# A change to a kernel

A Trainium2 kernel in raw Bass. Each change is traced through the code before it is run; then its result is given, and at the end why.

## The inputs

From the reference program:

~~~python
D_MODEL = 1024
BATCH = 1
SEQ = 256
DEPTH = 1
M_HEADS = 4
M_HEAD_DIM = 128
M_WIDTH = M_HEADS * M_HEAD_DIM
M_CONV = 4
M_CHUNK = 64
A_HEADS = 8
A_HEAD_DIM = 64
A_WIDTH = A_HEADS * A_HEAD_DIM
MOBA_BLOCK = 256
MOBA_TOPK = 3
Q_BLOCK = 64
ROPE_THETA = 10000.0
D_FF = ((8 * D_MODEL + 3 * 256 - 1) // (3 * 256)) * 256
N_MOD = 6
IN_SPLITS = (M_WIDTH, M_WIDTH, M_WIDTH, M_WIDTH, M_HEADS, M_HEADS, A_WIDTH, A_WIDTH, A_WIDTH, D_MODEL, D_MODEL)
D_IN = 4 * M_WIDTH + 2 * M_HEADS + 3 * A_WIDTH + 2 * D_MODEL
F_GATE_OFFSET = 4 * M_WIDTH + M_HEADS
RMS_EPS = 1e-6
DEPTH_2 = 2
N_MEM = 256
EPS = 1e-6
A_WIDTH_2 = 512
CONV_WIDTH = 3
POOL_WINDOWS = (2, 4, 8, 16)
POOL_GROUP = 128
B_WIDTH = 512
C_HEADS = 8
C_LATENT = 128
C_HEAD_DIM = 64
IDX_HEADS = 8
IDX_DIM = 64
DSA_TOPK_MAX = 256
Q_BLOCK_2 = 128
REL_BUCKETS = 32
REL_MAX_DIST = 128
D_HEADS = 4
D_KEY = 128
D_VAL = 128
CHUNK = 64
X_HEADS = 4
X_HEAD_DIM = 256
N_KEYS = 128
N_EXPERTS = 16384
PEER_HEADS = 8
PEER_TOPK = 16
def setup_inputs(seed=0):
    out = dict(first_inputs(seed))
    for name, value in second_inputs(seed + 1).items():
        if name != "x":
            out[name + "_2"] = value
    return out
def setup_inputs(seed=0):
    import zlib
    import numpy as np
    out = dict(_drawn_inputs(seed))
    spreads = {}
    factors = {'norm1_g': 7.333,
     'norm2_g': 4.44,
     'conv_b': 8.0,
     'm_norm_g': 7.896,
     'even_pool_scale_2': 3.864,
     'odd_kv_norm_2': 8.0,
     'odd_hg_norm_2': 8.0,
     'mem_norm_2': 8.0,
     'xattn_norm_2': 8.0,
     'peer_norm_2': 5.382,
     'final_norm_2': 2.826}
    for name, (base, spread) in spreads.items():
        noise = np.random.default_rng([zlib.crc32(name.encode()), seed]).standard_normal(out[name].shape)
        drawn = base * np.exp(spread * noise) if base else spread * noise
        out[name] = jnp.asarray(drawn.astype(out[name].dtype))
    for name, factor in factors.items():
        out[name] = (out[name] * factor).astype(out[name].dtype)
    return out
~~~

## The kernel

This version passes the check below. Parts that the changes do not touch are left out, as marked.

~~~python
from contextlib import ExitStack
import numpy as np
import concourse.bass as bass
from concourse import mybir
ALU = mybir.AluOpType
ACT = mybir.ActivationFunctionType
AXX = mybir.AxisListType.X
F32 = mybir.dt.float32
U32 = mybir.dt.uint32
I32 = mybir.dt.int32
F32R = mybir.dt.float32r
P = 128
S = 256
# ... lines 14 to 19 left out
REMOVED = -3e38
# ... lines 21 to 24 left out
CH, CR, CDH = 8, 128, 64
# ... lines 26 to 30 left out
PH, NK, PK = 8, 128, 16
SEL = PH * PK
# ... lines 33 to 41 left out
CHAINS = [(l, t) for l in range(2) for t in range(2)]
# ... lines 43 to 68 left out
    def add(self, stage, n=1, taker="vector", marks=None, hold=False):
# ... lines 70 to 93 left out
    def before(self, stage, i=0):
# ... lines 95 to 100 left out
def place_of(slot, size):
    h = head_of(slot)
    return h // 2, slice(h % 2 * size, (h % 2 + 1) * size)
# ... lines 104 to 176 left out
def make_plan():
# ... lines 178 to 224 left out
    for c in (2, 3):
        chain(p, c, CHAINS[c][1])
# ... lines 227 to 254 left out
def build(nc, io):
# ... lines 256 to 261 left out
    with ExitStack() as ctx:
        def sb(name, shape, dt=F32):
            return ctx.enter_context(nc.sbuf_tensor(name, shape, dt))
        def sem(name):
            return ctx.enter_context(nc.semaphore(name))
        X = sb("X", [P, NT, D])
# ... lines 268 to 283 left out
        arena = sb("arena", [P, 24576])
        banks = ctx.enter_context(nc.psum_tensor("banks", [P, 8, 512], F32))
        bias_scratch = nc.dram_tensor("bias_scratch", [8, 2 * S], F32).ap()
        def area(at, *shape):
            n = int(np.prod(shape))
            v = arena[:, at:at + n]
            if len(shape) == 1:
                return v
            names = "abc"[:len(shape)]
            return v.rearrange(f"p ({' '.join(names)}) -> p {' '.join(names)}", **dict(zip(names[1:], shape[1:])))
        def stat(at, *shape):
            n = int(np.prod(shape))
            v = st[:, at:at + n]
            if len(shape) == 1:
                return v
            names = "abc"[:len(shape)]
            return v.rearrange(f"p ({' '.join(names)}) -> p {' '.join(names)}", **dict(zip(names[1:], shape[1:])))
# ... lines 301 to 344 left out
        p_top = area(24448, PH, PK)
        p_eid = sb("p_eid", [P, NT, SEL], U32)
        p_idx = sb("p_idx", [P, 4, PK], U32)
        p_pos = sb("p_pos", [P, 2, PK], U32)
        p_bits = sb("p_bits", [P, 2, 2 * PK], U32)
        p_cand = sb("p_cand", [P, 2 * PK * PK])
        p_ab = sb("p_ab", [P, 2, 2 * PK])
        p_i12 = sb("p_i12", [P, 2, 2 * PK])
        lists = named_cols(small, SMALL, "pool_w").rearrange("p (a b k) -> p a b k", a=2, k=PK)
        p_v16, p_i16 = lists[:, 0], lists[:, 1]
        p_keys = [area(3712, 16, NK), area(7696, 16, NK)]
        p_work = [area(9856, 512), area(12816, 512)]
# ... lines 357 to 361 left out
        j_s = [[area(at, 4, NK) for at in (5760, 6272, 6784, 7296)], [area(at, 4, NK) for at in (10368, 10880, 13440, 13952)]]
        x_qT, x_PT, x_probs = area(9744, 8, P), area(10768, 4, NT, P), area(11792, 2, 512)
        p_qT, p_s = area(13840, 4, P), [area(at, 4, NK) for at in (9744, 10256, 10768, 16400)]
# ... lines 365 to 406 left out
        def S_(name):
            if name not in named:
                named[name] = sem(name)
            return named[name]
        class Steps:
# ... lines 412 to 418 left out
            def overlap(self, ins):
                n = self.count[id(self.own)] = self.count.get(id(self.own), 0) + 1
                ins.then_inc(self.own, 1)
                if n > 1:
                    self.eng.wait_ge(self.own, n - 1)
# ... lines 424 to 434 left out
        def after(eng, stage, i=0):
# ... lines 436 to 457 left out
        def parts_before(n):
            return PARTS * split.index(n)
# ... lines 460 to 472 left out
        def norms_at(c, n):
            return NT * 5 + norms_by_chain.index((c, n)) + 1
        block = ctx.enter_context(nc.Block())
        @block.sync
        def _(sp):
            def row(dst, name, at=0, n=None):
                a, w = ROWS[name]
                n = n or w
                return sp.dma_start(dst, io["rows"][0:1, a + at:a + at + n].to_broadcast([P, n]))
# ... lines 482 to 487 left out
            def load_masks(c):
                sp.wait_ge(pe_filled, plan.mark(f"p_s3.{c - 1}"))
                sp.wait_ge(S_("lists_ready"), PH)
                sp.dma_start(h_mask.rearrange("p a b -> p (a b)"), io["masks"]).then_inc(S_("masks_in"), 16)
            def tables(stage, i):
# ... lines 493 to 495 left out
                elif (stage, i) == ("x_k1", 1):
                    next_gain(0, norms_at(1, 5))
                    next_gain(1, norms_at(1, 6))
                elif stage == "o_ik.2":
                    sp.wait_ge(S_("lists_ready"), PH)
# ... lines 501 to 503 left out
                elif stage in ("o_hi.2", "o_hi.3"):
                    load_masks(int(stage[-1]))
                elif stage == "o_hq.2":
                    next_gain(2, norms_at(2, 7))
                elif stage == "o_hf.3":
                    next_gain(4, norms_at(2, 9))
                elif i == 0 and stage in ("o_ql.2", "o_ql.3"):
# ... lines 511 to 513 left out
                    src = bass.AP(tensor=bias_scratch.tensor, offset=P * (1 - c % 2), ap=[[1, P], [2 * S, 8], [1, S]])
                    sp.dma_start(hankel.rearrange("p (h s) -> p h s", h=8), src).then_inc(S_("hankel_in"), 16)
                elif i == 0 and stage in ("x_o.2", "x_o.3"):
# ... lines 517 to 523 left out
                elif i == 0 and stage == "o_out.3":
# ... lines 525 to 545 left out
        def _(po):
            def row(dst, name, at=0, n=None):
                a, w = ROWS[name]
                n = n or w
                return po.dma_start(dst, io["rows"][0:1, a + at:a + at + n].to_broadcast([P, n]))
            po.dma_start(rel_sb[:], io["rel_bias"]).then_inc(S_("rel_in"), 16)
            po.dma_start(onehot, io["onehot"]).then_inc(S_("onehot_in"), 16)
            po.dma_start(pos_i[:], io["pos"]).then_inc(S_("pos_in"), 16)
            po.wait_ge(S_("h0T_split"), 2)
            po.dma_start(small[:], io["small"]).then_inc(S_("small_in"), 16)
            row(b_rows, "gate_b", 0, 8 + 5 * BLK).then_inc(S_("b_rows_in"), 16)
            after(po, "bias_rows")
            po.dma_start(bias_scratch, rb_sb).then_inc(S_("scratch_written"), 16)
# ... lines 559 to 562 left out
            po.wait_ge(S_("lo_made"), SPLIT_RING)
            def low(stage, i=None, begin=0, end=PARTS):
                first = tile_no[stage]
                count = sum(st == stage for st, _ in tiles) if i is None else 1
                for n in range(first + (i or 0), first + (i or 0) + count):
                    skipped = SPLIT_RING if n == tile_no["z_qk"] else begin
                    assert parts_before(n) + skipped == lows[0]
                    for part in range(skipped, end):
                        slot = lows[0] % SPLIT_RING
                        lows[0] += 1
                        po.wait_ge(S_("hi_made"), lows[0])
                        po.tensor_tensor(W_lo[:, slot, :], W[:, (PARTS * n + part) % RAW_RING, :],
                                         W_hi[:, slot, :].bitcast(F32), ALU.subtract).then_inc(S_("lo_made"), 1)
            low("z_qk")
            low("z_n")
            def load_sums(first, end):
                for q in range(first, end):
                    i, part = q // PARTS, q % PARTS
                    if q >= SPLIT_RING:
                        po.wait_ge(S_("ada_summed"), 2 * PARTS + q - SPLIT_RING + 1)
                    po.dma_start(sum_in[:, q % SPLIT_RING, :], io["sums"][i][:, part * PW:(part + 1) * PW])\
                        .then_inc(S_(f"sum_landed{q % SPLIT_RING}"), 16)
            po.wait_ge(pe_filled, plan.mark("z_n", 9))
            load_sums(0, sum(PARTS_IN_M))
            po.wait_ge(S_("m_row_free"), 1)
            row(m_row, "m_norm").then_inc(S_("m_row_in"), 16)
            def load_gain(n):
                po.wait_ge(S_("h_ready"), NT * (n - 1))
# ... lines 591 to 593 left out
            po.wait_ge(pe_filled, plan.mark("ada9"))
            low("w_out", 0)
            po.wait_ge(pe_filled, plan.mark("merge1", 3))
            po.dma_start(mem_in, io["mem"].rearrange("b (t p) d -> p (b t) d", p=P)).then_inc(S_("mem_in"), 16)
            low("w_out", 1)
            po.wait_ge(S_("h_ready"), 2 * NT)
            low("ff_u0")
            load_gain(3)
            for i in range(1, NF // 2):
                low(f"ff_u{i}")
                if i == 5:
                    load_gain(4)
            low("down")
            po.wait_ge(pe_filled, plan.mark("down", 3))
            po.dma_start(e_mat.rearrange("p a b -> p (a b)"), io["pool_mat"]).then_inc(S_("mat_in"), 16)
            lows[0] += 2 * PARTS + 2
            po.wait_ge(S_("lo_made"), lows[0])
            low("x_v0a", 0, 2)
            low("x_v0b")
            load_gain(5)
            low("e_pv")
            load_gain(6)
            low("e_u")
            low("e_c")
            low("e_b")
            low("x_q")
# ... lines 620 to 626 stand in the diff
                    elif n >= RING:
                        po.wait_ge(rows_done, n - RING + 1 - added(n - RING + 1))
                    po.indirect_dma_start(rows[slot], None, io[f"uv{l}"],
                                          bass.IndirectOffsetOnAxis(ap=p_eid[:, t, j:j + 1], axis=0))\
                        .then_inc(row_landed[slot], 16)
        @block.tensor
        def _(pe):
            def claim(stage, i=0):
                b = plan.before(stage, i)
                if b:
                    pe.wait_ge(took[b[0]], b[1])
                return banks[:, plan.bank(stage, i), :]
            def busy(stage, n):
                bank = claim(stage)
                at, width = CONST["causal"]
                for _ in range(n):
                    pe.matmul(bank, ident, const[:, at:at + width], start=True, stop=True)
            def raw(n, part):
                return wait_landed(pe, n, part).rearrange("p (k n) -> p k n", k=2)
            def product(n, fills, act, one=None, ready=None):
                if one in (None, 0):
                    banks_ = [claim(stage, i) for stage, i, _ in fills]
                else:
                    banks_ = [banks[:, plan.bank(stage, i), :] for stage, i, _ in fills]
# ... lines 651 to 674 left out
            def cols_at(c, n):
                return slice(c, c + n)
# ... lines 677 to 701 left out
            def two_blocks(stage, i, c):
                return (stage, i, [(cols_at(b * S, S), cols_at(c + b * P, P), slice(0, S), True) for b in range(2)])
# ... lines 704 to 707 left out
            def natural(stage, n_tiles, act=None, first=None, at=0, ready=None):
                first = tile_no[stage] if first is None else first
                for n in range(n_tiles):
                    product(first + n, [(stage, at + 2 * n + t, [(slice(0, BLK), slice(0, BLK), cols_at(t * P, P), False)])
# ... lines 712 to 736 left out
            def weighted(stage, i, t, heads, PT, values, width, n_keys, last, slot=lambda h: h):
                after(pe, last)
                bank = claim(stage, i)
                for j, h in enumerate(heads):
                    for s in range(n_keys(t)):
                        mm = pe.matmul(bank[:, j * width:(j + 1) * width], PT[:, slot(h), s, t * P:(t + 1) * P],
                                       values(h, s),
# ... lines 744 to 788 left out
            wide = [(slice(0, BLK), slice(0, BLK), False)]
# ... lines 790 to 805 left out
            def gate(i):
                n, t = tile_no[f"gate{i // 2 * 2 + 1}"], i % 2
                bank = claim(f"gate{i}")
                for part in range(PARTS):
# ... lines 810 to 815 left out
                    elif t:
# ... lines 817 to 887 left out
            for p in range(2):
                bank = claim(f"m_g{p}")
                for h in range(2):
                    for t in range(NT):
                        g = gcol[:, t, 2 * p + h:2 * p + h + 1]
                        mm = pe.transpose(bank[:, h * S + t * P:h * S + (t + 1) * P], g.to_broadcast([P, P]), ident)
# ... lines 894 to 972 left out
            fills = [("x_v0b", t, [(slice(0, BLK), slice(0, BLK), cols_at(t * P, P), False)]) for t in range(NT)]
# ... lines 974 to 1002 left out
            for n in range(2):
                fills = [("e_out", 2 * n + t, [(slice(0, BLK), slice(0, BLK), cols_at(t * P, P), False)]) for t in range(NT)]
# ... lines 1005 to 1008 left out
            def odd(c, t):
                kt = t + 1
                turn_norm(c, 7, t)
                dense(f"o_ik.{c}", 0, [(slice(0, P + 8), slice(0, P + 8), False), (cols_at(S, P), cols_at(P + 8, P), True)])
# ... lines 1013 to 1049 left out
                for hd in range(HH):
                    d = slice(hd * P, (hd + 1) * P)
# ... lines 1052 to 1288 left out
        def _(act):
# ... lines 1290 to 1308 left out
            def high_S(src, b):
                act.activation(HT_hi[:, b:b + src.shape[1], :], src, ACT.Copy).then_inc(S_("hT_hi"), 1)
# ... lines 1311 to 1329 left out
            def leave(name, u, p, t, PT, n_keys):
                bank = filled(act, f"{name}_t{u}")
                kt = n_keys(t)
                src = bank.rearrange("p (h s t) -> p h s t", h=2, s=NT)[:, :, 0:kt, :]
# ... lines 1334 to 1355 left out
            def top_exp(c, n):
                w = p_g[:, CHAINS[c][1], 2 * PK * n:2 * PK * (n + 1)]
                act.wait_ge(S_("top_ready"), (PH // 2) * c + n + 1)
# ... lines 1359 to 1370 left out
            def take(out, stage, i=0, cut=None, scale=None):
                bank = filled(act, stage, i)
                src = bank if cut is None else bank[:, cut]
                if len(out.shape) == 3:
                    src = src.rearrange("p (a b) -> p a b", a=out.shape[1])
# ... lines 1376 to 1495 left out
            def odd(c, t):
# ... lines 1497 to 1529 left out
                act.wait_ge(S_("lists_ready"), (PH // 2) * c - t)
# ... lines 1531 to 1541 left out
                for u in range(4):
# ... lines 1543 to 1545 left out
                    src = bank.rearrange("p (h s) -> p h s", h=2)[:, :, 0:kt * P]
# ... lines 1547 to 1562 left out
                for u in range(4):
                    bank = filled(act, f"o{c}_t{u}")
                    src = bank.rearrange("p (h s t) -> p h s t", h=2, s=NT)[:, :, 0:kt, :]
# ... lines 1566 to 1607 left out
            def cross_turned(c, p, out):
                bank = filled(act, f"x_t.{c}", p)
                src = bank.rearrange("p (h s t) -> p h s t", h=2, s=NT)
# ... lines 1611 to 1691 left out
        def _(v):
            step = Steps(v, "vector_step", "vector")
            def tt(out, a, b, op, signal=None):
                step(v.tensor_tensor(out, a, b, op), signal)
            def ts(out, a, s1, op0, s2=None, op1=None, signal=None):
                step(v.tensor_scalar(out, a, s1, s2, op0, op1) if op1 else v.tensor_scalar(out, a, s1, None, op0), signal)
            def stt(out, a, s, b, op0, op1, signal=None, accum=None):
                step(v.scalar_tensor_tensor(out=out, in0=a, scalar=s, in1=b, op0=op0, op1=op1, accum_out=accum), signal)
# ... lines 1700 to 1743 left out
            def split_T(stage, halved=True):
                for i in range(4):
# ... lines 1746 to 1750 left out
                    step.free(v.tensor_tensor(HT_lo[p], bank, HT_hi[p].bitcast(F32), ALU.subtract), stage, i, wait=(i == 3))
            def split_S(src, b, signal):
                p = (slice(None), slice(b, b + src.shape[1]))
                splits[0] += 1
                v.wait_ge(S_("hT_hi"), splits[0])
                step(v.tensor_tensor(HT_lo[p], src, HT_hi[p].bitcast(F32), ALU.subtract), signal)
# ... lines 1757 to 1762 left out
            def softmax_max(name, units, mask, scale, between={}, parts={}):
                for u, (p, t) in enumerate(units):
# ... lines 1765 to 1770 left out
                    else:
                        ins = v.tensor_tensor(out, bank, mask(t).unsqueeze(1).to_broadcast([P, 2, S]), ALU.add)
                    step.free(ins, f"{name}_s{u}")
                    step(v.tensor_reduce(stat(616, 2), out, AXX, ALU.max))
# ... lines 1775 to 1783 left out
            def take_weighted(stage, i, out, sums, width, ready=None):
                n = out.shape[-1] // width
                bank = filled(v, stage, i)
                r = stat(640 - 8, n)
                if len(sums.shape) == 4:
                    r = r.rearrange("p (a b c) -> p a b c", b=2, c=2)
                step(v.reciprocal(r, sums))
                step.free(v.tensor_tensor(out.rearrange("p (h d) -> p h d", h=n), bank.rearrange("p (h d) -> p h d", h=n),
                                          stat(640 - 8, n).unsqueeze(2).to_broadcast([P, n, width]), ALU.mult), stage, i)
            def head_norm(x, heads, squares, tmp, t):
                tt(tmp, x, x, ALU.mult)
                step(v.tensor_reduce(squares[:, t, :], tmp.rearrange("p (h d) -> p h d", h=heads), AXX, ALU.add))
# ... lines 1796 to 1806 left out
            def sum_ada(i):
                acc = ada_sum[:, 2 * i + 1, :]
                for k in range(KD):
# ... lines 1810 to 1813 left out
                    else:
                        stt(acc, w[:, k % 2, :], stat(620 + k, 1), acc, ALU.mult, ALU.add, "ada_summed" if k % 2 else None)
# ... lines 1816 to 1826 left out
            tt(stat(448, 2 * KD), stat(448, 2 * KD), named_cols(cols, COLS, "mod1_b"), ALU.add)
            stt(scale, scale, 1.0, named_cols(cols, COLS, "norm1"), ALU.add, ALU.mult)
            def modulated(i):
                g, t = i // 2, i % 2
                bank = filled(v, "T0", i)
                for j in range(4):
# ... lines 1833 to 1835 left out
                    if j < 3:
                        step.overlap(ins)
                    else:
                        step.free(ins, "T0", i)
            def split_h0(i):
                g, t = i // 2, i % 2
                p = (slice(None), slice(4 * g, 4 * g + 4), slice(t * P, (t + 1) * P))
                splits[0] += 1
                v.wait_ge(S_("hT_hi"), splits[0])
                step(v.tensor_tensor(HT_lo[p], h0T[p], HT_hi[p].bitcast(F32), ALU.subtract), "h0T_split")
            def first_low(part):
                v.wait_ge(S_("hi_made"), part + 1)
                step(v.tensor_tensor(W_lo[:, part, :], W[:, (PARTS * tile_no["z_qk"] + part) % RAW_RING, :],
                                     W_hi[:, part, :].bitcast(F32), ALU.subtract), "lo_made")
# ... lines 1850 to 1870 left out
            def sum_parts(count):
                for q in range(summed[0], summed[0] + count):
# ... lines 1873 to 1878 left out
                    else:
                        stt(acc, w[:, 0, :], stat(620 + 2 * part, 1), acc, ALU.mult, ALU.add)
                    stt(acc, w[:, 1, :], stat(621 + 2 * part, 1), acc, ALU.mult, ALU.add, "ada_summed")
# ... lines 1882 to 1892 left out
            step.free(v.tensor_tensor(gates, bank[:, 0:16].rearrange("p (t g) -> p t g", t=NT),
                                      b_rows[:, 0:8].unsqueeze(1).to_broadcast([P, NT, 8]), ALU.add), "z_gate")
            absf = stat(32, NT, 4)
            stt(absf, gates[:, :, 4:8], -1.0, gates[:, :, 4:8], ALU.mult, ALU.max, "absf_ready")
            cw, cb = named_cols(cols, COLS, "conv_w"), named_cols(cols, COLS, "conv_b")
            for b0 in range(0, 8, 2):
                for j in range(4):
                    for b in (b0, b0 + 1):
                        if j == 0:
                            step.overlap(v.tensor_scalar(qkT[:, b, :], qk_raw[:, b, 0:S], cw[:, b:b + 1], cb[:, b:b + 1],
                                                         ALU.mult, ALU.add))
                        else:
                            step.overlap(v.scalar_tensor_tensor(
# ... lines 1906 to 1917 left out
            ts(turns, turns, 12582912.0, ALU.subtract)
            for c in TWO_PI:
                stt(ang, turns, -c, ang, ALU.mult, ALU.add)
            ts(sc[:, 0, :, :], ang, 3.1415925, ALU.min, -3.1415925, ALU.max)
            stt(ang, ang, -1.0, ang, ALU.mult, ALU.max)
            ts(sc[:, 1, :, :], ang, -1.0, ALU.mult, float(np.float32(np.pi / 2)), ALU.add, signal="angle_ready")
            def rotate():
                v.wait_ge(S_("sincos_ready"), 1)
                for t in range(NT):
                    x = Z[:, t, AQ:AQ + 2 * AW].rearrange("p (h a d) -> p h a d", a=2, d=32)
                    tmp = [rope_t[:, j, :].rearrange("p (h d) -> p h d", d=32) for j in range(4)]
                    sin, cos = (sc[:, j, t, :].unsqueeze(1).to_broadcast([P, 16, 32]) for j in range(2))
                    x1, x2 = x[:, :, 0, :], x[:, :, 1, :]
                    for j, (a, b) in enumerate(((x1, cos), (x2, sin), (x2, cos), (x1, sin))):
                        tt(tmp[j], a, b, ALU.mult)
                    tt(x1, tmp[0], tmp[1], ALU.subtract)
                    tt(x2, tmp[2], tmp[3], ALU.add, "rope_done" if t else None)
# ... lines 1935 to 1944 left out
            stt(lf, gates[:, :, 4:8], 0.0, absf, ALU.min, ALU.subtract, "logf_ready")
            bank = filled(v, "m_cum")
            step.free(v.tensor_copy(cum, bank[:, 0:8].rearrange("p (t g) -> p t g", t=NT)), "m_cum")
            tt(gcol, gates[:, :, 0:4], cum, ALU.subtract, "g_ready")
# ... lines 1949 to 1955 left out
            def m_log(u):
                p, t = m_units[u]
                w = scrA[:, u % 2, :].rearrange("p (h s) -> p h s", h=2)
                tt(w, g_row[:, p, :].rearrange("p (h s) -> p h s", h=2),
                   causal[:, t, :].unsqueeze(1).to_broadcast([P, 2, S]), ALU.add)
                step(v.tensor_reduce(stat(616, 2), w, AXX, ALU.max))
# ... lines 1962 to 1964 left out
            for u, (p, t) in enumerate(m_units):
# ... lines 1966 to 1971 left out
                for h in range(2):
                    c = slice(h * S, (h + 1) * S)
                    ins = v.scalar_tensor_tensor(out=probs[:, u % 2, c], in0=bank[:, c], scalar=MDH ** -0.5,
# ... lines 1975 to 1990 left out
            tt(floor, cum, negM, ALU.subtract, "m_stab_ready")
            stt(den, den, -1.0, den, ALU.mult, ALU.max)
            v.wait_ge(S_("m_floor_ready"), 1)
            tt(den, den, floor, ALU.max)
# ... lines 1995 to 1997 left out
            for t in range(NT):
                bank = filled(v, "m_pv", t)
                step.free(v.tensor_tensor(hm[:, t, :].rearrange("p (h d) -> p h d", h=MH),
                                          bank.rearrange("p (h d) -> p h d", h=MH),
                                          den[:, t, :].unsqueeze(2).to_broadcast([P, MH, MDH]), ALU.mult), "m_pv", t)
# ... lines 2003 to 2006 left out
            for t in range(NT):
                x = hm[:, t, :]
                tt(x.rearrange("p (h d) -> p h d", h=MH), x.rearrange("p (h d) -> p h d", h=MH),
                   stat(104, NT, 4)[:, t, :].unsqueeze(2).to_broadcast([P, MH, MDH]), ALU.mult)
                tt(x, x, m_row, ALU.mult)
                tt(Z[:, t, MO:MO + MW], x, Z[:, t, MO:MO + MW], ALU.mult)
# ... lines 2013 to 2022 left out
            sum_parts(PARTS * len(SUMMED) - sum(PARTS_IN_M) - sum(PARTS_IN_A.values()))
            step(v.tensor_copy(c_rep, stat(620, 8).unsqueeze(2).to_broadcast([P, KD, P])), "c_ready")
            for c in range(2):
                v.wait_ge(S_("gate_ready"), c + 1)
                for t in range(NT):
# ... lines 2028 to 2032 left out
                    tt(h, sg[:, 4 * c + t, :], sg[:, 4 * c + 2 + t, :], ALU.add, "merged_ready")
# ... lines 2034 to 2037 left out
            stt(mod[:, 4, :], mod[:, 4, :], 1.0, gain_of(1), ALU.add, ALU.mult)
# ... lines 2039 to 2053 left out
            def low(stage, part, i=0):
# ... lines 2055 to 2057 left out
                step(v.tensor_tensor(W_lo[:, q % SPLIT_RING, :], W[:, (PARTS * n + part) % RAW_RING, :],
                                     W_hi[:, q % SPLIT_RING, :].bitcast(F32), ALU.subtract), "lo_made")
# ... lines 2060 to 2083 left out
            for i in range(2):
                b = slice(2 * i, 2 * i + 2)
                step.free(v.tensor_tensor(e_cu[:, b, 2:], filled(v, "e_c", i).rearrange("p (b t) -> p b t", b=2), e_u[:, b, :],
                                          ALU.mult), "e_c", i)
            for b in range(4):
                y = e_y[:, b, :]
                ts(y, e_cu[:, b, 0:S], ec[:, b:b + 1], ALU.mult)
                for j in (1, 2):
                    stt(y, e_cu[:, b, j:j + S], ec[:, 4 * j + b:4 * j + b + 1], y, ALU.mult, ALU.add)
# ... lines 2093 to 2102 left out
            for i in range(2):
                b = slice(2 * i, 2 * i + 2)
# ... lines 2105 to 2110 left out
            def dots(g):
                c = at[0]
                l, t = CHAINS[c]
# ... lines 2114 to 2120 left out
                e = slice(g * GROUP, (g + 1) * GROUP)
                a = p_act[:, e]
                step.overlap(v.scalar_tensor_tensor(out=p_half[:, e], in0=a, scalar=0.5, in1=p_g[:, t, e], op0=ALU.mult,
                                                    op1=ALU.mult))
                stt(p_poly[:, e], a, 0.044715, a, ALU.mult, ALU.mult)
                stt(p_poly[:, e], p_poly[:, e], 1.0, a, ALU.add, ALU.mult, "dots_ready")
                if g and on_vector(row_of(c, g * GROUP - 1)[0]):
# ... lines 2128 to 2130 left out
                    stt(X[:, t, :], rows[slot][:, D:2 * D], p_w[:, j:j + 1], X[:, t, :], ALU.mult, ALU.add, "row_added")
                work = p_work[CHAINS[min(c + 1, 3)][0]]
                if g - 3 in HEADS_AT[c]:
                    top_gates(*HEADS_AT[c][g - 3])
                if g - 1 in HEADS_AT[c]:
                    top_keys(*HEADS_AT[c][g - 1], work)
                if g in LISTS_AT[c]:
                    top_lists(*LISTS_AT[c][g])
                if g + 1 in HEADS_AT[c]:
                    top_heads(*HEADS_AT[c][g + 1], work)
# ... lines 2141 to 2151 left out
            def add_rows(c):
                t = CHAINS[c][1]
# ... lines 2154 to 2157 left out
            def norm1(c, n, t, signal="h_ready"):
# ... lines 2159 to 2166 left out
                stt(H[:, t, :], X[:, t, :], stat(608 + t, 1), g, ALU.mult, ALU.mult, signal)
# ... lines 2168 to 2170 left out
            def odd(c, t):
# ... lines 2172 to 2176 left out
                stt(h_tmp[:, 0, :], o_c[:, t, 0:P], 1.0, o_c[:, t, 0:P], ALU.mult, ALU.mult, accum=stat(288, 1))
                rstd(stat(288, 1), stat(290, 1), CR)
                v.wait_ge(S_("odd_in"), 48)
                stt(o_c[:, t, 0:P], o_c[:, t, 0:P], stat(290, 1), kv_row, ALU.mult, ALU.mult, "ckv_ready")
                top = h_x.rearrange("p a b -> p (a b)")
                if c == 2:
                    tt(top, lb_row[:, 0, :], lb_row[:, 1, :], ALU.max)
                    tt(lb_row[:, 0, :], lb_row[:, 0, :], top, ALU.subtract)
                    tt(lb_row[:, 1, :], lb_row[:, 1, :], top, ALU.subtract, "lb_diff")
                feed(2)
                if c == 2:
                    v.wait_ge(S_("lb_exp"), 1)
                    tt(top, lb_row[:, 0, :], lb_row[:, 1, :], ALU.add)
                    step(v.reciprocal(top, top))
                    tt(lb_row[:, 0, :], lb_row[:, 0, :], top, ALU.mult)
# ... lines 2192 to 2194 left out
                tt(h_f, h_f, lb_row[:, 1, :], ALU.mult)
                tt(h_f, h_f, lb_row[:, 0, :], ALU.add)
# ... lines 2197 to 2203 left out
                def scores(n):
                    bank = filled(v, f"h_s{n}.{c}").rearrange("p (h t) -> p h t", h=HH)
                    m = h_mask[:, 2 * n + 1, :].unsqueeze(1).to_broadcast([P, HH, P])
                    step.free(v.tensor_tensor(h_sc if n == 1 else h_tmp, bank, m, ALU.mult), f"h_s{n}.{c}")
                    if n > 1:
                        tt(h_sc, h_sc, h_tmp, ALU.add)
                for n in range(len(LEVELS)):
                    after(v, f"h_d{n}.{c}")
                    if n == 0 and t == 0:
                        tt(h_K0, h_kT, h_E[0], ALU.mult, "level_ready")
                    elif n == 0:
                        tt(h_E[0], h_qT, h_E[0], ALU.mult, "level_ready")
                    else:
                        tt(h_KE[n % 2], h_kT, h_E[n % 3], ALU.mult)
                        tt(h_E[n % 3], h_qT, h_E[n % 3], ALU.mult, "level_ready")
# ... lines 2219 to 2223 left out
                step.free(v.tensor_tensor(h_tmp, bank, ident.unsqueeze(1).to_broadcast([P, HH, P]), ALU.mult), f"h_diag.{c}")
                tt(h_sc, h_sc, h_tmp, ALU.add, "hscores_ready")
                feed(2)
                ts(o_iw, o_c[:, t, P:P + 8], IH ** -0.5, ALU.mult)
                score, work, mask = o_score[:, 0:n_keys], o_work[:, 0:n_keys], o_mask[:, 0:n_keys]
                for u in range(4):
                    after(v, f"idx.{c}", u)
                    for h in range(2):
# ... lines 2232 to 2235 left out
                        else:
                            stt(score, rel, o_iw[:, hd:hd + 1], score, ALU.mult, ALU.add, "rel_used" if h else None)
                tt(work, score, causal[:, t, 0:n_keys], ALU.add)
                feed()
                for r in range(TOPK // 8):
                    step(v.max(stat(464, 8), work))
                    step(v.match_replace(work, stat(464, 8), work, REMOVED))
                    if r == 3:
                        feed()
                ts(work, work, REMOVED / 2, ALU.is_gt, NEG, ALU.mult)
                tt(mask, work, causal[:, t, 0:n_keys], ALU.add)
# ... lines 2247 to 2249 left out
                tt(h_tmp.rearrange("p a b -> p (a b)"), h_o, h_o, ALU.mult)
                step(v.tensor_reduce(sq, h_tmp, AXX, ALU.add))
                rstd(sq, stat(304, 4), P)
                by_head = h_o.rearrange("p (h d) -> p h d", h=HH)
                tt(by_head, by_head, stat(304, 4).unsqueeze(2).to_broadcast([P, HH, P]), ALU.mult)
                tt(h_o, h_o, h_row, ALU.mult)
                tt(yd, h_o, h_g, ALU.mult, "yd_ready")
                feed()
                def largest(u):
# ... lines 2259 to 2262 left out
                    step.free(v.tensor_tensor(out, bank, mask.unsqueeze(1).to_broadcast([P, 2, n_keys]), ALU.add), f"o{c}_s{u}")
                    step(v.tensor_reduce(stat(616, 2), out, AXX, ALU.max))
# ... lines 2265 to 2282 left out
                    cross_max(c, p, 612)
                feed(2)
                for g in range(2):
                    take_weighted(f"x_pv.{c}", g, H[:, t, g * BLK:(g + 1) * BLK], stat(272 + 2 * g, 2), XDH)
                feed(3)
                add_half(f"x_o.{c}", 0, t)
                feed()
                add_half(f"x_o.{c}", 1, t)
            def cross_max(c, p, bias):
                bank = filled(v, f"x_s.{c}", p).rearrange("p (h s) -> p h s", h=2)
                step(v.tensor_reduce(stat(616, 2), bank, AXX, ALU.max))
                ts(stat(bias + 2 * p, 2), stat(616, 2), -XDH ** -0.5, ALU.mult, signal="x_max_ready")
            def joint():
                for t in range(NT):
                    for p in range(2):
                        cross_max(t, p, (612, 320)[t])
                for t in range(NT):
                    for g in range(2):
                        take_weighted(f"x_pv.{t}", g, H[:, t, g * BLK:(g + 1) * BLK], stat((272, 328)[t] + 2 * g, 2), XDH)
                def add(i):
                    xs = X[:, i % 2, i // 2 * BLK:(i // 2 + 1) * BLK]
                    step.free(v.tensor_tensor(xs, filled(v, "x_o", i), xs, ALU.add), "x_o", i)
                for i in range(3):
                    add(i)
# ... lines 2307 to 2315 stand in the diff
            o_iw = stat(312, 8)
            def top16(jobs):
                for values, index, src, work in jobs:
                    step.overlap(v.max(values[:, 0:8], src))
                for values, index, src, work in jobs:
                    step.overlap(v.max_index(index[:, 0:8], values[:, 0:8], src))
                for values, index, src, work in jobs:
                    step.overlap(v.match_replace(work, values[:, 0:8], src, REMOVED))
                for values, index, src, work in jobs:
                    step.overlap(v.max(values[:, 8:16], work))
# ... lines 2326 to 2368 stand in the diff
                step(v.tensor_reduce(stat(616, 2), g, AXX, ALU.add))
                step(v.reciprocal(stat(616, 2), stat(616, 2)))
                tt(g, g, stat(616, 2).unsqueeze(2).to_broadcast([P, 2, PK]), ALU.mult)
            def queries(c, t):
                norm1(c, 9, t)
                feed(4)
                top_lists(c, 0)
                top_heads(c, 0, p_work[1])
                top_keys(c, 0, p_work[1])
                feed()
                top_gates(c, 0)
                feed()
            joint()
            drain()
            lead(1)
            add_rows(0)
            feed()
            for c in (2, 3):
                t = CHAINS[c][1]
                odd(c, t)
                cross(c, t)
                queries(c, t)
                drain()
                lead(c)
# ... lines 2393 to 2399 left out
def constants():
    f = np.float32
    const = np.zeros((P, NCONST), f)
    def put(name, a):
        at, n = CONST[name]
        const[:, at:at + n] = a
    r = np.arange(P)
    put("ident", np.eye(P))
    put("flip", np.eye(P)[::-1])
    put("ones", 1.0)
    q = np.arange(S).reshape(NT, P).T
    put("causal", np.where(np.arange(S)[None, None] <= q[:, :, None], 0.0, NEG).reshape(P, NT * S))
    put("tri", r[:, None] <= r[None])
    half = ADH // 2
    put("freq", (f(10000.0) ** (-np.arange(half, dtype=f) / f(half)))[None])
    put("iota", np.arange(16)[None])
# ... lines 2416 to 2437 left out
def lay_out(a):
    def std(w):
        k = w.shape[0] // P
        return w.reshape(k, P, w.shape[1]).transpose(1, 0, 2).reshape(P, -1)
    def cut(w):
        return [std(w[:, c:c + BLK]) for c in range(0, w.shape[1], BLK)]
    w_in = a["w_in"][0]
    o = MW * 4 + 2 * MH
    ada = cut(a["ada_w"][0])
    kv = [cut(w) for w in a["xattn_wkv_2"]]
    t = ada[:4] + cut(w_in[:, 0:2 * MW]) + cut(w_in[:, 2 * MW:4 * MW]) + cut(w_in[:, o:o + 3 * AW])
    g = o + 3 * AW
    gate_0, gate_2, gate_1, gate_3 = cut(w_in[:, g:g + 2 * D])
# ... lines 2451 to 2454 left out
    t += cut(a["w_out"][0]) + [ada[10]]
    for i in range(NF // 2):
        c = slice(2 * P * i, 2 * P * (i + 1))
# ... lines 2458 to 2461 left out
    e = cut(a["even_w_in_2"][0])
    t += kv[0] + [e[3], e[0], e[1], e[2]] + cut(np.roll(a["even_w_out_2"][0], -512, 0))
    wi = a["odd_w_in_2"][0]
    for l in range(2):
        if l:
            c0 = 1024
            iq0, ik0, iw0, h0 = c0 + CR, c0 + CR + 512, c0 + CR + 576, c0 + CR + 584
# ... lines 2469 to 2471 left out
            hq, hf, hi, hg = cut(wi[:, h0:h0 + 2048])
            t += [hf, hi, hg, hq] + cut(wi[:, iq0:iq0 + 512]) + cut(wi[:, 0:1024])
            t += cut(a["odd_w_out_2"][0])
        t += cut(a["xattn_wq_2"][l]) + cut(a["xattn_wo_2"][l]) + cut(a["peer_wq_2"][l])
# ... lines 2476 to 2491 left out
    pos = a["positions"].reshape(NT, P).T
    keys = a["peer_keys_2"].transpose(0, 4, 1, 2, 3).reshape(2, P, 16 * NK)
    return {"weights": weights, "sums": np.stack(ada[4:10]), "cols": cols, "small": small, "rows": rows, "pos": pos, "rel_bias": a["rel_bias_2"],
# ... lines 2495 to 2497 left out
def kernel(**inputs):
# ... lines 2499 to 2502 left out
    io = {n[3:]: nc.dram_tensor(n, x.shape, mybir.dt.from_np(x.dtype), kind="ExternalInput").ap() for n, x in arrays.items()}
# ... lines 2504 to 2506 left out
~~~

## The check

Each version is built for the chip and then run in the instruction-level simulator with its race detector on. The run must end, and the outputs must be finite and agree with the reference within bounds. A version can fail by a data race, a semaphore race, a deadlock, NaN or inf, wrong values, a read of memory that it has not written, or a refusal by the build. The simulator fills memory that was never written with NaN and refuses most reads of bytes that still belong to an earlier tile.

## Change 1, to the kernel above

~~~diff
--- before.py
+++ after.py
@@ -620,7 +620,9 @@
             for c, (l, t) in enumerate(CHAINS):
                 for j in range(SEL):
                     n, slot, turn = row_of(c, j)
-                    if j % (2 * PK) == 0:
+                    if (c, j) == (0, 0):
+                        po.wait_ge(S_("first_eid_ready"), 1)
+                    elif j % (2 * PK) == 0 or (c, j) == (0, PK):
                         po.wait_ge(S_("eid_ready"), c * (PH // 2) + j // (2 * PK) + 1)
                     if n >= RING and on_vector(n - RING):
                         po.wait_ge(S_("row_added"), added(n - RING + 1))
@@ -2307,9 +2309,10 @@
                 norm1(0, 6, 0)
                 add(3)
                 norm1(1, 6, 1)
-                top_lists(0, 0)
-                top_heads(0, 0, p_work[0])
-                top_keys(0, 0, p_work[0])
+                for h in range(2):
+                    top_lists(0, 0, (h,))
+                    top_heads(0, 0, p_work[0], (h,))
+                    top_keys(0, 0, p_work[0], (h,))
                 top_gates(0, 0)
                 lead(0)
                 feed()
@@ -2326,43 +2329,48 @@
                 for values, index, src, work in jobs:
                     step.overlap(v.max_index(index[:, 8:16], values[:, 8:16], work))
                 step.all()
-            def top_lists(c, n):
+            def top_lists(c, n, heads=(0, 1)):
                 after(v, f"p_s{n}.{c}")
                 b0, src, work = 4 * n, j_s[c][n] if c < 2 else p_s[n], p_work[c // 2]
-                top16([(p_v16[:, b0 + j, :], p_idx[:, j, :], src[:, j, :], work[:, j * NK:(j + 1) * NK]) for j in range(4)])
-                step(v.tensor_copy(p_i16[:, b0:b0 + 4, :], p_idx[:]), "lists_ready")
-            def top_heads(c, n, work):
-                h0 = 2 * n
-                v16 = p_v16.rearrange("p (h a) k -> p h a k", a=2)[:, h0:h0 + 2]
-                shape = [P, 2, PK, PK]
-                tt(p_cand[:].rearrange("p (h a b) -> p h a b", a=PK, b=PK), v16[:, :, 0, :].unsqueeze(3).to_broadcast(shape),
+                js = range(2 * heads[0], 2 * heads[-1] + 2)
+                top16([(p_v16[:, b0 + j, :], p_idx[:, j, :], src[:, j, :], work[:, j * NK:(j + 1) * NK]) for j in js])
+                step(v.tensor_copy(p_i16[:, b0 + js[0]:b0 + js[-1] + 1, :], p_idx[:, js[0]:js[-1] + 1, :]),
+                     "lists_ready" if 1 in heads else None)
+            def top_heads(c, n, work, heads=(0, 1)):
+                h0, those = 2 * n, slice(heads[0], heads[-1] + 1)
+                v16 = p_v16.rearrange("p (h a) k -> p h a k", a=2)[:, h0:h0 + 2][:, those]
+                shape = [P, len(heads), PK, PK]
+                tt(p_cand[:].rearrange("p (h a b) -> p h a b", a=PK, b=PK)[:, those], v16[:, :, 0, :].unsqueeze(3).to_broadcast(shape),
                    v16[:, :, 1, :].unsqueeze(2).to_broadcast(shape), ALU.add)
                 cut = [slice(h * S, (h + 1) * S) for h in range(2)]
-                top16([(p_top[:, h0 + h, :], p_pos[:, h, :], p_cand[:, cut[h]], work[:, cut[h]]) for h in range(2)])
-                top = p_top[:, h0:h0 + 2, :]
-                tt(gates_of(c, n), top, top[:, :, 0:1].to_broadcast([P, 2, PK]), ALU.subtract, "top_ready")
+                top16([(p_top[:, h0 + h, :], p_pos[:, h, :], p_cand[:, cut[h]], work[:, cut[h]]) for h in heads])
+                top = p_top[:, h0:h0 + 2, :][:, those]
+                tt(gates_of(c, n)[:, those], top, top[:, :, 0:1].to_broadcast([P, len(heads), PK]), ALU.subtract,
+                   "top_ready" if 1 in heads else None)
             def gates_of(c, n):
                 return p_g[:, CHAINS[c][1], 2 * PK * n:2 * PK * (n + 1)].rearrange("p (h k) -> p h k", h=2)
-            def top_keys(c, n, work):
-                t, n_top = CHAINS[c][1], 2 * PK
-                pos = p_pos[:].rearrange("p h k -> p (h k)")
-                step.overlap(v.tensor_scalar(p_bits[:, 0, :], pos, 4, None, ALU.logical_shift_right))
-                step(v.tensor_scalar(p_bits[:, 1, :], pos, 15, None, ALU.bitwise_and))
-                step(v.tensor_copy(p_ab[:], p_bits[:]))
-                i16 = p_i16.rearrange("p (h a) k -> p h a k", a=2)[:, 2 * n:2 * n + 2]
-                eq = [p_cand[:], work]
+            def top_keys(c, n, work, heads=(0, 1)):
+                t, n_top, k0 = CHAINS[c][1], len(heads) * PK, heads[0] * PK
+                here, those = slice(k0, k0 + n_top), slice(heads[0], heads[-1] + 1)
+                pos = p_pos[:].rearrange("p h k -> p (h k)")[:, here]
+                step.overlap(v.tensor_scalar(p_bits[:, 0, here], pos, 4, None, ALU.logical_shift_right))
+                step(v.tensor_scalar(p_bits[:, 1, here], pos, 15, None, ALU.bitwise_and))
+                step(v.tensor_copy(p_ab[:, :, here], p_bits[:, :, here]))
+                i16 = p_i16.rearrange("p (h a) k -> p h a k", a=2)[:, 2 * n:2 * n + 2][:, those]
+                eq = [x[:, k0 * PK:(k0 + n_top) * PK] for x in (p_cand[:], work)]
                 for a in range(2):
                     step.overlap(v.tensor_tensor(eq[a].rearrange("p (n m) -> p n m", m=PK),
-                                                 p_ab[:, a, :].unsqueeze(2).to_broadcast([P, n_top, PK]),
+                                                 p_ab[:, a, here].unsqueeze(2).to_broadcast([P, n_top, PK]),
                                                  iota.unsqueeze(1).to_broadcast([P, n_top, PK]), ALU.is_equal))
                 for a in range(2):
                     eq4 = eq[a].rearrange("p (h k m) -> p h k m", k=PK, m=PK)
-                    step.overlap(v.tensor_tensor(eq4, eq4, i16[:, :, a, :].unsqueeze(2).to_broadcast([P, 2, PK, PK]), ALU.mult))
+                    step.overlap(v.tensor_tensor(eq4, eq4, i16[:, :, a, :].unsqueeze(2).to_broadcast([P, len(heads), PK, PK]),
+                                                 ALU.mult))
                 for a in range(2):
-                    step.overlap(v.tensor_reduce(p_i12[:, a, :], eq[a].rearrange("p (n m) -> p n m", m=PK), AXX, ALU.add))
+                    step.overlap(v.tensor_reduce(p_i12[:, a, here], eq[a].rearrange("p (n m) -> p n m", m=PK), AXX, ALU.add))
                 step.all()
-                stt(p_eid[:, t, n_top * n:n_top * (n + 1)], p_i12[:, 0, :], float(NK), p_i12[:, 1, :], ALU.mult, ALU.add,
-                    "eid_ready")
+                stt(p_eid[:, t, 2 * PK * n + k0:2 * PK * n + k0 + n_top], p_i12[:, 0, here], float(NK), p_i12[:, 1, here],
+                    ALU.mult, ALU.add, "eid_ready" if 1 in heads else "first_eid_ready")
             def top_gates(c, n):
                 g = gates_of(c, n)
                 v.wait_ge(S_("top_exp"), (PH // 2) * c + n + 1)
~~~

### Trace

**Step 1. The diff, hunk by hunk.**
- Pool queue, row gather: `(c, j) == (0, 0)` waits on a new semaphore `first_eid_ready` at 1. `(0, PK)`, that is j = 16, now waits on `eid_ready`. The gather reads `p_eid`.
- `joint()`: one `top_lists` / `top_heads` / `top_keys` round for chain 0, n 0 becomes two rounds, with `heads` (0,) and then (1,).
- `top_lists`: `js` runs over the heads' two lists each. It touches `p_v16`, `p_idx`, `p_work`, `p_i16` and `lists_ready`.
- `top_heads`: `p_cand`, `p_top`, `p_pos`, `work` and the gates are sliced to `those`. The `top16` job list becomes `for h in heads`. `top_ready` is raised only with head 1.
- `top_keys`: `p_bits`, `p_ab` and `p_i12` are sliced by `here`, `eq` and `p_eid` by ranges counted from `k0`. The signal is `eid_ready` or `first_eid_ready`.

**Step 2. Are the Pool waits satisfiable, and do they cover the bytes read?**
For (0, 0) the wait is `first_eid_ready` ≥ 1. It is raised by the first round's `stt(p_eid[:, t, ...])`, with n = 0, k0 = 0, n_top = 16, so columns 0:16 are written. Gathers j = 0..15 read columns 0..15.

At j = 16 the wait is `eid_ready` ≥ 0·4 + 16//32 + 1 = 1, raised by the second round, which writes columns 16:32. At j = 32 it is ≥ 2, and at j = 96 it is ≥ 4. For c = 1, j = 0 gives ≥ 5, as before. The last, c = 3, j = 96, gives 12 + 3 + 1 = 16.

Each (c, n) still raises `eid_ready` once, since the default `heads=(0, 1)` contains 1. `first_eid_ready` is raised once, by one engine, and met by one wait on Pool. Pool reads of columns 0..15 and the vector write of 16:32 name different bytes. This part holds.

**Step 3. Counts of `lists_ready` and `top_ready`.**
Round (0,) passes None to both and round (1,) raises each once, so the totals are unchanged. `top_exp(0, 0)` waits for `top_ready` ≥ 1 and reads both heads' gates. Head 0's gate write comes before head 0's `top_keys`, which contains `step.all()`. The body of `all` is among the left-out lines; its use as a closing barrier is what the surrounding code relies on. No deadlock appears: the vector queue waits on nothing new from another engine.

**Step 4. Shapes and slices for heads (1,).**
`js = range(2, 4)`, so `p_idx[:, 2:4]` is copied to `p_i16[:, 2:4]`, two rows on each side. In `top_heads`, `those = slice(1, 2)` and `shape` is [P, 1, 16, 16], which agrees with `p_cand` viewed as [P, 2, 16, 16] and sliced. `cut[1]` is 256:512.

In `top_keys`, `k0 = 16`, `here` is 16:32, and `eq` takes columns 256:512, viewed as [P, 16, 16] and then [P, 1, 16, 16]. `i16[:, :, a, :]` has shape [P, 1, 16], unsqueezed and broadcast to match. Every operand stays in SBUF with its former dtype. Nothing is out of bounds, and apart from the scores in `j_s` and the constant `iota`, every column read is written in the same round.

**Step 5. `top16` under `overlap`, with two jobs (`top_lists`).**
`overlap` increments `own` on the instruction and then executes `self.eng.wait_ge(self.own, n - 1)`. So on return only the instruction just issued may still be running; everything before it has completed.

With two jobs, number the instructions from 1 locally:
- 1 is max of job 0, and 2 is max of job 1. After 2 is issued, the queue waits for 1.
- 3 is `max_index` of job 0, which reads values written by 1: complete.
- 4 is `max_index` of job 1, which reads values from 2. After 3 the queue waited for 2: complete.
- 5 and 6 are the `match_replace` pair. 7 is max of `work` of job 0, written by 5, and 5 was waited for after 6.

Each consumer is two places behind its producer, so the allowance of one instruction in flight is safe. The former calls had four jobs here and two in `top_heads`.

**Step 6. `top16` with one job (`top_heads`, heads (0,)).**
What does `[... for h in heads]` give? Exactly one tuple: `p_top[:, 0, :]`, `p_pos[:, 0, :]`, `p_cand[:, 0:256]`, `work[:, 0:256]`. Let max be instruction n:
- n: `v.max(values[:, 0:8], src)` writes `p_top[:, 0, 0:8]`; the queue then waits for n − 1.
- n+1: `v.max_index(index[:, 0:8], values[:, 0:8], src)` reads `p_top[:, 0, 0:8]`. No wait for n stands between them. The wait for n comes only after n+1 has been issued.
- n+2: `match_replace` reads the values from n, which is complete by then, and writes `work[:, 0:256]`. The wait after it is for n+1.
- n+3: `v.max(values[:, 8:16], work)` reads the `work` that n+2 writes, with n+2 not waited for.
- n+4: `max_index` reads `values[:, 8:16]`, written by n+3, also not waited for.

That is three read-after-write pairs with nothing between them. Does the vector queue's own order close them? The Trainium skill, in "VectorE: DVE Perf Modes", says that the drain after an operation is not a data-visibility fence: a consecutive read on the same engine returned stale data with no semaphore between. Queue order therefore does not make the later read wait until the earlier write is complete.

Could an unseen part of `overlap` wait for n? Its printed body ends with the conditional wait for n − 1. A full wait there would make the separate `step.all()` pointless. `step.all()` itself stands after the five loops, too late for these pairs. Round (1,) repeats the same three pairs on head 1.

**Step 7. The producer ahead of the max.**
`p_cand` is written by `tt`, a full `step`, whose body is left out. The same `tt` then `top16` order stood in the former code, and the changed slices only narrow it. No separate finding rests on it.

**Step 8. `overlap` in `top_keys`.**
The two `p_bits` writes use `overlap` then `step`, and the copy follows the step. The `is_equal` pair is followed by the `mult` pair: `mult` on `eq[0]` comes two places after `is_equal` on `eq[0]`, which is safe. The reduce pair has the same spacing, then `step.all()`. These pairs run over `a`, not over heads, so their length of two survives the split. They hold.

**Step 9. Reuse of `work` and `p_cand` between rounds.**
Round (1,) `top_lists` uses `work[:, 256:512]`, while round (0,) touched columns 0:256 and ended with `step.all()` and the `stt`. No conflict is found.

**Step 10. Weighing.**
The waits, counts and shapes of the split are consistent. The fault is the one-job `top16`: `overlap` leaves one instruction running, and with a single job three dependent instructions directly follow a producer of theirs. This is present on every schedule, and is met first at `max_index` in `top_heads(0, 0, p_work[0], (0,))`. The race detector is expected to report an unordered write and read of `p_top` on the vector engine before any output is compared.

Verdict before the run: it fails with a data race (chance of passing: 4 in 100).

### Result

The version failed with a data race.

~~~text
RaceCondition: Single-core race (core 0)
READ(arena) without proper synchronization with prior op WRITE(arena) which is DVE instruction #534, but this READ is only synchronized with DVE instructions through #533.
Prior Instruction I-15785 : DVE Max wait:S[vector_step]>=293 out=[dt.float32@arena_set+24448:[[24576, 128], [1, 8]]] in=[dt.float32@p_cand_set:[[512, 128], [1, 256]]]  update:S[vector_step]++1
Current Instruction I-15787 : DVE MaxIndex wait:S[vector_step]>=293 out=[dt.uint32@p_pos_set:[[32, 128], [1, 8]]] in=[dt.float32@arena_set+24448:[[24576, 128], [1, 8]], dt.float32@p_cand_set:[[512, 128], [1, 256]]]  update:S[vector_step]++1
~~~

## Trying a fix

Step 6 found it: I-15785 is the first `max`, DVE #534, and writes `p_top` at arena 24448; `MaxIndex` I-15787 waits only for `vector_step` 293, covering #533. All three one-job producers, both `max` calls and `match_replace`, need a full `step`.

~~~diff
--- before.py
+++ after.py
@@ -2319,12 +2319,13 @@
             o_iw = stat(312, 8)
             def top16(jobs):
+                made = step.overlap if len(jobs) > 1 else step
                 for values, index, src, work in jobs:
-                    step.overlap(v.max(values[:, 0:8], src))
+                    made(v.max(values[:, 0:8], src))
                 for values, index, src, work in jobs:
                     step.overlap(v.max_index(index[:, 0:8], values[:, 0:8], src))
                 for values, index, src, work in jobs:
-                    step.overlap(v.match_replace(work, values[:, 0:8], src, REMOVED))
+                    made(v.match_replace(work, values[:, 0:8], src, REMOVED))
                 for values, index, src, work in jobs:
-                    step.overlap(v.max(values[:, 8:16], work))
+                    made(v.max(values[:, 8:16], work))
                 for values, index, src, work in jobs:
                     step.overlap(v.max_index(index[:, 8:16], values[:, 8:16], work))
~~~

With one job each producer is now waited for before its reader; calls with two or four jobs stay as they were. Instruction and signal counts do not change. The remaining risk is the earlier gather: its first rows may land while round (1,) runs, and the row slots' placement is among the left-out lines. An overlap with that round's operands is unlikely, since similar lists are read beside gathers later. Chance of passing: 89 in 100.

The patched version passed the check.

The run confirms that waiting on both `max` calls and `match_replace` clears the race, and that nothing behind it fails; no run tested the three lines apart, and the patched version was not run on a chip. The patch cures the fault. That `step` waits for its own instruction rests on a left-out body, which the try did not say. One-job calls give up the overlap behind these three instructions; no other printed place needs mending.

## Why change 1 failed

A read must be ordered after the write it depends on; the rule comes from the message and from the closing wait of `overlap`. Before the change, `for h in range(2)` put the other job's instruction between each producer and its consumer. A chip would likely be harmed too (not run): the Trainium skill, in "VectorE: DVE Perf Modes", reports stale reads between consecutive vector operations without a semaphore.

The trace in hindsight. The trace's forecast was right, and step 6 decided it. Its three uncovered pairs recount; the message shows the first, and no run shows the other two on their own. The two-job spacing of step 5 and the largest Pool wait, 12 + 3 + 1 = 16, also recount.

Steps 3 and 7 leaned on left-out bodies, `step.all()` and `step`. The patched version settles for the simulator that the two-job calls and the split waits hold. It still has the new semaphore and the per-head slices. The trace named no second fault, and none showed.

To carry over. When a change shortens a list of interleaved jobs whose helper waits only for the previous instruction, recount the distance between each producer and its consumer at the new length. With one job they become neighbours, and vector queue order does not cover the read.
